# A change to a kernel

A Trainium2 kernel in raw Bass. Each change is traced through the code before it is run; then its result is given, and at the end why.

## The inputs

From the reference program:

~~~python
D_MODEL = 2048
BATCH = 1
SEQ = 256
DEPTH = 1
CHUNK = 64
PLE_DIM = 256
DN_HEADS = 16
DN_HEAD_DIM = 128
DN_WIDTH = DN_HEADS * DN_HEAD_DIM
SHORT_CONV = 4
CONV_CH = D_MODEL
CONV_KERNEL = 31
N_BRANCHES = 2
EPS = 1e-6
IN_SIZES = (3 * DN_WIDTH,
            DN_WIDTH,
            DN_HEADS,
            DN_HEADS,
            2 * CONV_CH,
            CONV_CH,
            N_BRANCHES * D_MODEL)
IN_COLS = sum(IN_SIZES)
N_HEADS = 16
QK_NOPE_DIM = 128
ROPE_DIM = 64
V_HEAD_DIM = 128
Q_LORA_RANK = 512
KV_LORA_RANK = 512
MLA_WIDTH = N_HEADS * V_HEAD_DIM
CONV_WIDTH = D_MODEL
CONV_K = 3
ROPE_THETA = 10000.0
RMS_EPS = 1e-6
BLOCK_Q = 128
IN_SPLIT = [
    Q_LORA_RANK,
    KV_LORA_RANK,
    ROPE_DIM,
    MLA_WIDTH,
    CONV_WIDTH,
    CONV_WIDTH,
    CONV_WIDTH,
    CONV_WIDTH,
    D_MODEL,
    D_MODEL,
]
IN_TOTAL = sum(IN_SPLIT)
_drawn_inputs = setup_inputs
def setup_inputs(seed=0):
    out = dict(first_inputs(seed))
    for name, value in second_inputs(seed + 1).items():
        if name != "x":
            out[name + "_2"] = value
    return out
def setup_inputs(seed=0):
    import zlib
    import numpy as np
    out = dict(_drawn_inputs(seed))
    spreads = {}
    factors = {'b_gate': 8.0,
     'b_dw': 2.892,
     'ln_b': 6.536,
     'pre_norm_g_2': 2.822,
     'q_a_norm_g_2': 8.0,
     'kv_a_norm_g_2': 8.0,
     'post_norm_g_2': 5.432}
    for name, (base, spread) in spreads.items():
        noise = np.random.default_rng([zlib.crc32(name.encode()), seed]).standard_normal(out[name].shape)
        drawn = base * np.exp(spread * noise) if base else spread * noise
        out[name] = __import__('jax').numpy.asarray(drawn.astype(out[name].dtype))
    for name, factor in factors.items():
        out[name] = (out[name] * factor).astype(out[name].dtype)
    return out
~~~

## The kernel

This version passes the check below. Parts that the changes do not touch are left out, as marked.

~~~python
from contextlib import ExitStack
import concourse.bass as bass
from concourse import mybir
ALU = mybir.AluOpType
ACT = mybir.ActivationFunctionType
AX = mybir.AxisListType
F32 = mybir.dt.float32
F32R = mybir.dt.float32r
I32 = mybir.dt.int32
P = 128
TOK = 256
TT = TOK // P
# ... lines 13 to 75 left out
OWN = ((8, 9, 10, (11, 14), 15, 16), (16, 18, 19, (20, 22), 23, 24), (24, 25, 26, (27, 29), 30, 31))
LN_TANH, LN_SILU, LN_HI, LN_LO = (12, 16, 20, 24), (13, 17, 21, 25), (14, 18, 22, 26), (15, 19, 23, 27)
OWN_SILU = [step[4] for step in OWN]
# ... lines 79 to 124 left out
    def wait(self, lag=0):
# ... lines 126 to 139 left out
def build_layer(nc, t, out):
# ... lines 141 to 165 left out
    with ctx:
# ... lines 167 to 298 left out
        X = ctx.enter_context(nc.psum_tensor("aux", [P, 4, NB], F32))
# ... lines 300 to 302 left out
        def used(ph, hl, i=0):
            return HL + ph.h0 + hl + 1 + i * ph.hn
        def freed(ph, bl, i=0):
# ... lines 306 to 384 left out
        def _(pool):
# ... lines 386 to 502 left out
            def columns_k(i, first):
                heads = bass.ds(i * GH, GH)
                inverse_norm(i, 2, 9, 1, 0.5)
                if not first:
# ... lines 507 to 517 left out
                pool.wait_ge(sem("oT_lo"), 2 * (d + 1))
# ... lines 519 to 618 left out
        def _(act):
# ... lines 620 to 743 left out
            def own(ph, hl, i, first):
                for n, (evac, _, pad, (_, conv_end), silu, back) in enumerate(OWN):
                    if hl == back + 1 and n < 2:
                        dst = (qtok, ktok)[n]
                        act.wait_ge(sem("tok_tr"), i * 3 + (n + 1))
                        if not first:
                            act.wait_ge(sem(("qT_tr", "kT_tr")[n]), i * 2)
                        c.inc(nc.scalar.copy(dst[:, 0].rearrange("p h d -> p (h d)"), X[:, 2]))
                        sig(nc.scalar.copy(dst[:, 1].rearrange("p h d -> p (h d)"), X[:, 3]), "tok_ready", i * 2 + (n + 1))
                        sig(A(cy[:].rearrange("p h n -> p (h n)"), dst[:].rearrange("p t h d -> p (t h d)"), ACT.Square),
                            "qk_sq", i * 2 + (n + 1))
                for n, (evac, _, pad, (_, conv_end), silu, back) in enumerate(OWN):
                    if hl == evac:
                        if n or not first:
                            act.wait_ge(sem("ch_tr"), i * 3 + n)
                        act.wait_ge(w_used, used(ph, 8 * n + 7, i))
                        for x in range(TT):
                            nc.scalar.copy(praw[:, x], acc[:, n % 2, x]).then_inc(acc_free[n % 2], 1)
                    if hl == pad:
                        act.wait_ge(sem("ch_tr"), i * 3 + (n + 1))
                        act.wait_ge(sem("conv4_done"), i * 3 + (n + 1))
                        b = OWN_BANKS[n]
                        c.inc(nc.scalar.copy(cpad[:, 0:2, SHORT - 1:], X[:, b].rearrange("p (a b) -> p a b", a=2)))
                        sig(nc.scalar.copy(cpad[:, 2:4, SHORT - 1:], X[:, b + 1].rearrange("p (a b) -> p a b", a=2)),
                            "cpad_ready", i * 3 + (n + 1))
                    if hl == silu:
                        act.wait_ge(sem("conv4_done"), i * 3 + (n + 2))
                        if n or not first:
                            act.wait_ge(sem("tok_tr"), i * 3 + n)
                        sig(A(cth[:].rearrange("p t n -> p (t n)"), cy[:].rearrange("p h n -> p (h n)"), ACT.Tanh, scale=0.5),
                            "cth_ready", i * 3 + (n + 1))
# ... lines 775 to 788 left out
                    sig(nc.scalar.copy(dst[:, x].rearrange("p h d -> p (h d)"), X[:, banks[x]]), name, dv(per, at + x + 1))
            def delta(hl, dv):
                if hl == 1:
                    bank_copies(kT, (0, 1), "kT_tr", dv, "kT_ready")
                if hl == 2:
                    for x in range(TT):
                        act.wait_ge(sem("decay_done"), dv(2, x + 1))
                        sig(A(decT[:, x].rearrange("p h i -> p (h i)"), X[:, x], ACT.Exp), "decT_ready", dv(2, x + 1))
                if hl == 4:
                    bank_copies(qT, (0, 1), "qT_tr", dv, "qT_ready")
                if hl == 5:
                    bank_copies(tinv, (2, 3), "tinv_tr", dv, "tinv_ready")
                if hl == 16:
                    bank_copies(us, (0, 1), "uw_done", dv, "uw_ready", 4)
                    bank_copies(wT, (2, 3), "uw_done", dv, "uw_ready", 4, 2)
                if hl in (18, 20, 22, 24):
                    n = (hl - 18) // 2
                    x, rows = n // 2, slice(n % 2 * SEQ_CHUNK, (n % 2 + 1) * SEQ_CHUNK)
                    act.wait_ge(sem("o_done"), dv(4, n + 1))
                    sig(nc.scalar.copy(otok[rows, x].rearrange("p h d -> p (h d)"), X[rows, 1]), "o_ready", dv(4, n + 1))
                if hl == 25:
                    sig(A(xs[:].rearrange("p t h d -> p (t h d)"), otok[:].rearrange("p t h d -> p (t h d)"), ACT.Square), "o_sq", dv(2, 1))
                if hl == 27:
                    act.wait_ge(sem("o_rstd"), dv(1, 1))
                    for x in range(TT):
                        for h in range(GH):
                            ins = A(otok[:, x, h], otok[:, x, h], ACT.Copy, scale=dcol[:, 10, x, h:h + 1])
                            if (x, h) != (TT - 1, GH - 1):
                                c.inc(ins)
                    sig(ins, "o_sq", dv(2, 2))
                if hl == 30:
                    act.wait_ge(sem("oT_tr"), dv(1, 1))
                    for q in range(2):
                        sig(A(oh[:, 2 * q:2 * q + 2], X[:, q].rearrange("p (a b) -> p a b", a=2), ACT.Copy, scale=pc2[:, R2_DN:R2_DN + 1]),
                            "oT_hi", dv(2, q + 1))
            ph = PH["QKVZ"]
            def ln_values(q):
                act.wait_ge(sem("ln_norm"), q + 1)
                if q:
                    act.wait_ge(sem("ln_lo"), q)
                for a in range(CT):
                    kt = CT * q + a
                    ins = A(lnt[:, a], y[:, kt], ACT.Tanh, scale=lnh[:, kt, 0:1], bias=lnh[:, kt, 1:2])
                    if a < CT - 1:
                        c.inc(ins)
                    else:
                        ins.then_inc(sem("ln_value"), 1)
            for hl in range(ph.hn):
                if hl in OWN_SILU:
                    own(ph, hl, 0, True)
                ahead(ph, hl)
                if hl < 4:
                    z_steps_end(hl)
                if hl not in OWN_SILU:
                    own(ph, hl, 0, True)
                if hl == 2:
                    act.wait_ge(sem("mean_done"), 1)
                    sig(nc.scalar.copy(rows[:], X[:, 0, 0:TOK]), "rows_ready", 1)
                if hl == 11:
                    act.wait_ge(sem("rstd_rows"), 1)
                    act.wait_ge(sem("ln_centered"), NJ)
                    sig(nc.scalar.copy(rows[:], X[:, 1, 0:TOK]), "rows_ready", 2)
                if 4 <= hl < 4 + NJ:
                    q = hl - 4
                    act.wait_ge(sem("ln_centered"), q + 1)
                    if q:
                        act.wait_ge(sem("ln_sq_used"), q)
                    sig(A(lnsq[:].rearrange("p a b -> p (a b)"), y[:, CT * q:CT * (q + 1)].rearrange("p a b -> p (a b)"), ACT.Square), "ln_sq", q + 1)
                if hl in LN_TANH:
                    ln_values(LN_TANH.index(hl))
                if hl in LN_HI:
                    q = LN_HI.index(hl)
                    act.wait_ge(sem("ln_out"), q + 1)
                    if q:
                        act.wait_ge(sem("uT_out"), 32 * q)
                    sig(nc.scalar.copy(luh[:].rearrange("p a b -> p (a b)"), lnt[:].rearrange("p a b -> p (a b)")), "ln_hi", q + 1)
            values(0)
            z_tanh(ph, 0)
            act.wait_ge(sem("uT_out"), 32 * NJ)
            c.restart()
# ... lines 869 to 880 stand in the diff
            dv = lambda per, n: (NJ - 1) * per + n
            ph = PH["YB"]
            for hl in range(ph.hn):
                ahead(ph, hl)
                delta(hl, dv)
            def transposed_hi(banks, dst, tr, tr_value, name, value, scale):
                act.wait_ge(sem(tr), tr_value)
                for q in range(2):
                    sig(A(dst(q), X[:, banks[q]].rearrange("p (a b) -> p a b", a=2), ACT.Copy, scale=scale), name, value - 1 + q)
            def merged_hi(dst, j, base):
                transposed_hi((0, 1), lambda q: dst[:, CT * j + 2 * q:CT * j + 2 * q + 2],
                              "m_tr", base + j + 1, "m_hi", 2 * (base + j) + 2, 0.5)
            ph = PH["YA"]
            for hl in range(ph.hn):
                ahead(ph, hl)
                if at_block(hl, 2) is not None:
                    merged_hi(r2h, at_block(hl, 2), OP_M)
            def evac_square(dst, ssq, scratch, ph, bl, i, scale=lambda x: 1.0):
                s = (ph.b0 + bl) % 2
                act.wait_ge(w_used, used(ph, 8 * bl + 7, i))
                for x in range(TT):
                    c.link(A(dst(x), acc[:, s, x], ACT.Copy, scale=scale(x)))
                for x in range(TT):
                    A(scratch(x), dst(x), ACT.Square, accum_out=ssq(x)).then_inc(acc_free[s], 1)
                act.wait_ge(acc_free[s], freed(ph, bl, i))
            act.wait_ge(sem("p_tr"), 1)
            sig(nc.scalar.copy(pTh[:].rearrange("p a b -> p (a b)"), X[:, 2]), "p_hi", 1)
            ph = PH["MIX"]
            def mix_block(j):
                evac_square(lambda x: mix[:, x, j * NB:(j + 1) * NB], lambda x: stat[:, 16 + NJ * x + j:17 + NJ * x + j],
                            lambda x: e[:, x, 0:NB], ph, j, 0)
            for hl in range(ph.hn):
                ahead(ph, hl)
                if hl == 2:
                    merged_hi(r2h, NJ - 1, OP_M)
                if at_block(hl, 0) is not None:
                    mix_block(at_block(hl, 0))
            mix_block(NJ - 1)
            ph = PH["PLEP"]
            for hl in range(ph.hn):
                ahead(ph, hl)
                if hl % 2:
                    act.wait_ge(w_used, used(ph, hl))
                    for s in range(2):
                        for x in range(TT):
                            nc.scalar.copy(e[:, x, (hl - 1 + s) * NB:(hl + s) * NB], acc[:, s, x]).then_inc(acc_free[s], 1)
            def stationary_block(dst, j, base, scale=lambda kt: 1.0):
                act.wait_ge(sem("op_tr"), base - OP_X1 + j + 1)
                bank0 = 2 * (j % 2)
                for q in range(2):
                    for a in range(2):
                        kt = CT * j + 2 * q + a
                        ins = A(dst[:, kt], X[:, bank0 + q, a * TOK:(a + 1) * TOK], ACT.Copy, scale=scale(kt))
                        if a == 0:
                            c.inc(ins)
                    sig(ins, "op_hi", 2 * (base + j) + q + 1)
            for j in range(NJ):
                stationary_block(r1h, j, OP_X1)
                if j < 2:
                    ahead(PH["PLEG"], j)
            ph = PH["PLEG"]
            def ple_gate(j):
                half_tanh(pth, j % 2, used(ph, 8 * j + 7), "tanh_ready")
            def ple_squares(j):
                act.wait_ge(sem("ple_gated"), j + 1)
                for x in range(TT):
                    sig(A(pth[:, x], e[:, x, j * NB:(j + 1) * NB], ACT.Square, accum_out=stat[:, 24 + NJ * x + j:25 + NJ * x + j]),
                        "row_sq", ROWS_X + 2 * j + x + 1)
            act.wait_ge(sem("p_hi"), 1)
            for hl in range(ph.hn):
                if hl >= 2:
                    ahead(ph, hl)
                if at_block(hl, 0) is not None:
                    ple_gate(at_block(hl, 0))
                if at_block(hl, 1) is not None:
                    ple_squares(at_block(hl, 1))
            ple_gate(NJ - 1)
            ple_squares(NJ - 1)
            for j in range(NJ):
                stationary_block(r2h, j, OP_H2, lambda kt: pc[:, kt, R_GPRE2:R_GPRE2 + 1])
# ... lines 961 to 1076 left out
        def _(dve):
# ... lines 1078 to 1190 left out
            def conv_steps(steps, slot, first, last):
                n, m = len(steps), last - first + 1
                if first <= slot <= last:
                    for k, a, i in steps[n * (slot - first) // m:n * (slot - first + 1) // m]:
# ... lines 1195 to 1247 left out
            def own(ph, hl, i):
                if hl == 0:
                    for n in range(3):
                        c.link(V.tensor_copy(wq4[:, n], pc[:, bass.ds(i * GH, GH), R_SC + SHORT * n:R_SC + SHORT * (n + 1)]))
                for n, (_, _, _, (conv, conv_end), silu, back) in enumerate(OWN):
                    if hl == conv:
                        dve.wait_ge(sem("cpad_ready"), i * 3 + (n + 1))
                    if conv <= hl <= conv_end:
                        steps, m = [(k, h) for k in range(SHORT) for h in range(GH)], conv_end - conv + 1
                        for k, h in steps[16 * (hl - conv) // m:16 * (hl - conv + 1) // m]:
                            c.wait(GH - 1)
                            win, w = cpad[:, h, k:k + TOK], wq4[:, n, h, k:k + 1]
                            if k == 0:
                                c.inc(V.tensor_scalar(cy[:, h], win, w, None, ALU.mult))
                            else:
                                c.inc(V.scalar_tensor_tensor(cy[:, h], win, w, cy[:, h], ALU.mult, ALU.add))
                    if hl == conv_end:
                        c.wait()
                        dve.sem_inc(sem("conv4_done"), 1)
                    if hl == silu:
                        dve.wait_ge(sem("cth_ready"), i * 3 + (n + 1))
                        sig(V.scalar_tensor_tensor(flat(cth), flat(cth), 1.0, flat(cy), ALU.add, ALU.mult), "s_ready", i * 3 + (n + 1))
                    if hl == back + 2 and n < 2:
                        dve.wait_ge(sem("qk_sq"), i * 2 + (n + 1))
                        sig(V.tensor_reduce(col(8 + n), cy[:].rearrange("p a n -> p (a n)").rearrange("p (m d) -> p m d", d=DK), AX.X, ALU.add),
                            "qk_square", i * 2 + (n + 1))
                if hl == 31:
                    dve.wait_ge(sem("cols_ready"), i + 1)
                    c.link(V.tensor_tensor(th(ktok), th(ktok), over(col(2), DK), ALU.mult))
                    c.link(V.tensor_tensor(th(kb), th(ktok), over(col(3), DK), ALU.mult))
                    dve.sem_inc(sem("kb_ready"), 1)
            def z_silu(ph, i):
                dve.wait_ge(sem("tanh_ready"), i + (TANH_Z + 1))
                gated(lambda x: sz[:, x].rearrange("p h d -> p (h d)"), lambda x: cth[:, x], 1, used(ph, 31, i), freed(ph, 3, i))
            def delta(hl, dv):
                if hl == 0:
                    sig(V.tensor_tensor(th(gm), rep(tri_incl[:], TC2), over(col(7), P), ALU.mult), "gm_ready", dv(1, 1))
                if hl == 2:
                    c.link(V.tensor_tensor(th(qtok), th(qtok), over(col(0), DK), ALU.mult))
                    sig(V.tensor_tensor(th(qd), th(qtok), over(col(1), DK), ALU.mult), "q_scaled", dv(1, 1))
                if hl == 8:
                    c.inc(V.tensor_tensor(th(kbe), th(ktok), over(col(4), DK), ALU.mult))
                if hl == 10:
                    sig(V.tensor_tensor(th(ke), th(ktok), over(col(5), DK), ALU.mult), "k_scaled", dv(1, 1))
                    c.wait()
                if hl == 1:
                    dve.wait_ge(sem("kbT_tr"), dv(1, 1))
                    sig(V.tensor_copy(th(kbT), banks(2)), "kbT_ready", dv(1, 1))
                if hl == 3:
                    dve.wait_ge(sem("B_done"), dv(1, 1))
                    dve.wait_ge(sem("decT_ready"), dv(2, 2))
                    sig(V.tensor_tensor(th(bf), banks(2), th(decT), ALU.mult), "bf_ready", dv(1, 1))
                    c.inc(V.tensor_tensor(th(decT), th(decT), rep(tri_incl[:], TC2), ALU.mult))
                    c.link(V.tensor_tensor(th(xs), th(bf), rep(m1u[:], TC2), ALU.mult))
                    sig(V.tensor_tensor(th(uinv), rep(ident[:], TC2), th(xs), ALU.subtract), "uinv_ready", dv(1, 1))
                if hl == 4:
                    dve.wait_ge(sem("qdT_tr"), dv(1, 1))
                    sig(V.tensor_copy(th(qdT), banks(2)), "qdT_ready", dv(1, 1))
                if hl == 5:
                    dve.wait_ge(sem("qk_done"), dv(1, 1))
                    sig(V.tensor_tensor(th(qkT), banks(0), th(decT), ALU.mult), "qkT_ready", dv(1, 1))
                for l in range(LEVELS):
                    if hl == 6 + 2 * l:
                        dve.wait_ge(sem("lx_done"), dv(LEVELS, l + 1))
                        sig(V.tensor_tensor(th(xs), banks(0), rep(lvl[:, l, :], TC2), ALU.mult), "xs_ready", dv(LEVELS, l + 1))
                    if hl == 7 + 2 * l:
                        dve.wait_ge(sem("ly_done"), dv(LEVELS, l + 1))
                        s = 4 << l
                        late = lambda ap: ap.rearrange("p t h (b s) -> p (t h b) s", s=s)[:, :, s // 2:]
                        early = lambda ap: ap.rearrange("p t h (b s) -> p (t h b) s", s=s)[:, :, 0:s // 2]
                        bank4 = lambda b: X[:, b:b + 2].rearrange("p t (h d) -> p t h d", h=GH)
                        ins = V.tensor_tensor(late(uinv[:]), late(uinv[:]), late(bank4(0)), ALU.subtract)
                        if l < LEVELS - 1:
                            c.inc(ins)
                            ins = V.tensor_tensor(early(tinv[:]), early(tinv[:]), early(bank4(2)), ALU.subtract)
                        sig(ins, "inv_ready", dv(LEVELS, l + 1))
                        c.wait()
                for n in range(NCH):
                    x, rows = n // 2, slice(n % 2 * SEQ_CHUNK, (n % 2 + 1) * SEQ_CHUNK)
                    if hl == 17 + 2 * n and n:
                        dve.wait_ge(sem("scan_done"), dv(SCAN, 2 * n))
                        v = us[rows, x].rearrange("p h d -> p (h d)")
                        sig(V.tensor_tensor(v, v, X[rows, 0], ALU.subtract), "scan_ready", dv(SCAN, 2 * n))
                    if hl == 18 + 2 * n and n < NCH - 1:
                        dve.wait_ge(sem("scan_done"), dv(SCAN, 2 * n + 1))
                        if n == 0:
                            sig(V.tensor_copy(state[:].rearrange("p h d -> p (h d)"), X[:, 0]), "scan_ready", dv(SCAN, 1))
                        else:
                            for h in range(GH):
                                ins = V.scalar_tensor_tensor(state[:, h], state[:, h], degl[:, x, n % 2, h:h + 1],
                                                             X[:, 0, h * DK:(h + 1) * DK], ALU.mult, ALU.add)
                                if h < GH - 1:
                                    c.inc(ins)
                            sig(ins, "scan_ready", dv(SCAN, 2 * n + 1))
                            c.wait()
                if hl == 25:
                    dve.wait_ge(sem("o_sq"), dv(2, 1))
                    sig(V.tensor_reduce(col(11), th(xs), AX.X, ALU.add), "o_square", dv(1, 1))
                if hl == 28:
                    dve.wait_ge(sem("o_sq"), dv(2, 2))
                    sig(V.tensor_tensor(th(otok), th(otok), th(sz), ALU.mult), "o_gated", dv(1, 1))
                if hl == 31:
                    for q in range(2):
                        dve.wait_ge(sem("oT_hi"), dv(2, q + 1))
                        sig(V.scalar_tensor_tensor(ol[:, 2 * q:2 * q + 2], X[:, q].rearrange("p (a b) -> p a b", a=2), pc2[:, R2_DN:R2_DN + 1],
                                                   oh[:, 2 * q:2 * q + 2].bitcast(F32), ALU.mult, ALU.subtract), "oT_lo", dv(2, q + 1))
            dve.wait_ge(sem("gate_out"), 32 * NJ)
            c.link(V.memset(cpad[:, :, 0:SHORT - 1], 0.0))
            dve.sem_inc(sem("conv4_done"), 1)
            q4 = lambda tile, q: tile[:, CT * q:CT * (q + 1)]
            for hl in range(ph.hn):
                if hl in OWN_SILU:
                    own(ph, hl, 0)
                ahead(ph, hl)
                if hl == 1:
                    z_gate(NJ - 1)
                if hl not in OWN_SILU:
                    own(ph, hl, 0)
                if hl == 8:
                    dve.wait_ge(sem("ln_sq_used"), NJ)
                    sig(V.tensor_copy(var[:], X[:, 0:TT, 0]), "square_ready", SQ_LN)
                if hl == 9:
                    dve.wait_ge(sem("rstd_ready"), RSTD_LN)
                    for x in range(TT):
                        c.inc(V.tensor_scalar(rdiag[:, x], ident[:], var[:, x:x + 1], float(D), ALU.mult, ALU.mult))
                    c.wait()
                    dve.sem_inc(sem("rdiag_ready"), 1)
                if hl in LN_SILU:
                    q = LN_SILU.index(hl)
                    dve.wait_ge(sem("ln_value"), 2 * (q + 1))
                    sig(V.scalar_tensor_tensor(lnt[:], lnt[:], 1.0, lnsq[:], ALU.add, ALU.mult), "ln_silu", q + 1)
                if hl in LN_LO:
                    q = LN_LO.index(hl)
                    dve.wait_ge(sem("ln_hi"), q + 1)
                    sig(V.tensor_tensor(lul[:], lnt[:], luh[:].bitcast(F32), ALU.subtract), "ln_lo", q + 1)
            z_silu(ph, 0)
            c.restart()
# ... lines 1385 to 1395 stand in the diff
            ph = PH["YB"]
            dv = lambda per, n: (NJ - 1) * per + n
            def branch_b(j):
                dve.wait_ge(sem(f"tile_landed{j % 2}"), 16 * (j // 2 + 1))
                gated(lambda x: gy[:, x, j * NB:(j + 1) * NB], lambda x: gth[j % 2][:, x].rearrange("p h d -> p (h d)"),
                      j % 2, used(ph, 8 * j + 7), freed(ph, j))
                dve.sem_inc(sem("gy_ready"), 1)
            for hl in range(ph.hn):
                ahead(ph, hl)
                delta(hl, dv)
                if hl and hl % 8 == 0:
                    branch_b(hl // 8 - 1)
            branch_b(NJ - 1)
            def merge(j):
                dve.wait_ge(sem(f"tile_landed{j % 2}"), 16 * (j // 2) + 48)
                gated(lambda x: mtmp[:, x], lambda x: gth[j % 2][:, x].rearrange("p h d -> p (h d)"), j % 2,
                      used(PH["YA"], 8 * j + 7), freed(PH["YA"], j))
                sig(V.tensor_tensor(mtmp, mtmp, gy[:, :, j * NB:(j + 1) * NB], ALU.add), "m_ready", OP_M + j + 1)
            def merged_lo(hi, lo, j, base):
                for q in range(2):
                    dve.wait_ge(sem("m_hi"), 2 * (base + j) + q + 1)
                    kt = slice(CT * j + 2 * q, CT * j + 2 * q + 2)
                    sig(V.scalar_tensor_tensor(lo[:, kt], X[:, q].rearrange("p (a b) -> p a b", a=2), 0.5,
                                               hi[:, kt].bitcast(F32), ALU.mult, ALU.subtract), "m_lo", 2 * (base + j) + q + 1)
            ph = PH["YA"]
            for hl in range(ph.hn):
                ahead(ph, hl)
                if at_block(hl, 0) is not None:
                    merge(at_block(hl, 0))
                if at_block(hl, 2) is not None:
                    merged_lo(r2h, r2l, at_block(hl, 2), OP_M)
            dve.wait_ge(sem("p_hi"), 1)
            sig(V.tensor_tensor(flat(pTl), X[:, 2], flat(pTh).bitcast(F32), ALU.subtract), "p_lo", 1)
            ph = PH["MIX"]
            def mix_gain(j):
                js = slice(j * NB, (j + 1) * NB)
                dve.wait_ge(acc_free[j % 2], freed(PH["MIX"], j))
                c.link(V.tensor_tensor(mix[:, :, js], mix[:, :, js], rep(gpost[:, js], TT), ALU.mult))
            dve.wait_ge(sem("gains_landed"), 32)
            for hl in range(ph.hn):
                ahead(ph, hl)
                if hl == 0:
                    merge(NJ - 1)
                if hl == 2:
                    merged_lo(r2h, r2l, NJ - 1, OP_M)
                if at_block(hl, 1) is not None:
                    mix_gain(at_block(hl, 1))
            squares = lambda k: stat[:, k:k + TT * NJ].rearrange("p (t j) -> p t j", t=TT)
            dve.wait_ge(acc_free[1], freed(ph, NJ - 1))
            sig(V.tensor_reduce(stat[:, 4:6], squares(16), AX.X, ALU.add), "square_ready", SQ_MIX)
            mix_gain(NJ - 1)
            ph = PH["PLEP"]
            for hl in range(ph.hn):
                ahead(ph, hl)
            dve.wait_ge(sem("rstd_ready"), RSTD_MIX)
            def lo_block(hi, lo, j, gain, base):
                for q in range(2):
                    sig(stationary_lo(hi, lo, CT * j + 2 * q, X[:, 2 * (j % 2) + q], gain, "op_hi", 2 * (base + j) + q + 1),
                        "op_lo", 2 * (base + j) + q + 1)
            for j in range(NJ):
                js = slice(j * NB, (j + 1) * NB)
                dve.wait_ge(sem(f"tile_landed{j % 2}"), 64 + 16 * (j // 2 + 1))
                c.inc(V.scalar_tensor_tensor(mix[:, 0, js], mix[:, 0, js], stat[:, 6:7], xres[:, j % 2, 0], ALU.mult, ALU.add))
                sig(V.scalar_tensor_tensor(mix[:, 1, js], mix[:, 1, js], stat[:, 7:8], xres[:, j % 2, 1], ALU.mult, ALU.add), "op_ready", j + 1)
                if j:
                    lo_block(r1h, r1l, j - 1, lambda kt: 1.0, OP_X1)
                if j in (1, 2):
                    ahead(PH["PLEG"], j - 1)
            lo_block(r1h, r1l, NJ - 1, lambda kt: 1.0, OP_X1)
            ph = PH["PLEG"]
            def ple(j):
                js = slice(j * NB, (j + 1) * NB)
                dve.wait_ge(sem("tanh_ready"), TANH_PLE + j + 1)
                for x in range(TT):
                    V.scalar_tensor_tensor(e[:, x, js], pth[:, x], 1.0, e[:, x, js], ALU.add, ALU.mult).then_inc(acc_free[j % 2], 1)
                dve.wait_ge(acc_free[j % 2], freed(ph, j))
                dve.sem_inc(sem("ple_gated"), 1)
            gained = lambda j: e[:, :, j * NB:(j + 1) * NB] if j < NJ - 1 else xres[:, 0]
            def ple_gain(j):
                js = slice(j * NB, (j + 1) * NB)
# ... lines 1476 to 1669 left out
        def _(pe):
# ... lines 1671 to 1766 left out
            def own(ph, hl, i):
                for n, (_, to_channels, _, _, _, back) in enumerate(OWN):
                    if hl == to_channels:
                        pe.wait_ge(acc_free[n % 2], freed(ph, n, i))
                        if n == 1:
                            pe.wait_ge(sem("tok_ready"), i * 2 + 1)
                        channels_first(cols(praw), OWN_BANKS[n]).then_inc(sem("ch_tr"), 1)
                    if hl == back:
                        pe.wait_ge(sem("s_ready"), i * 3 + (n + 1))
                        pf = cth[:].rearrange("p a b -> p (a b)")
                        for x in range(TT):
                            for h in range(GH):
                                ins = T.transpose(X[:, 2 + x, h * DK:(h + 1) * DK], pf[:, h * TOK + x * P:h * TOK + (x + 1) * P], ident[:])
                        ins.then_inc(sem("tok_tr"), 1)
# ... lines 1781 to 1793 left out
                    pe.wait_ge(sem("kb_ready"), dv(1, 1))
# ... lines 1795 to 1870 left out
            for hl in range(ph.hn):
# ... lines 1872 to 1892 left out
                own(ph, hl, 0)
            with pe.Fori(1, NJ) as i:
                dv = lambda per, n: i * per + (n - per)
                for hl in range(ph.hn):
# ... lines 1897 to 1903 left out
                    own(ph, hl, i)
# ... lines 1905 to 2100 left out
~~~

## The check

Each version is built for the chip and then run in the instruction-level simulator with its race detector on. The run must end, and the outputs must be finite and agree with the reference within bounds. A version can fail by a data race, a semaphore race, a deadlock, NaN or inf, wrong values, a read of memory that it has not written, or a refusal by the build. The simulator fills memory that was never written with NaN and refuses most reads of bytes that still belong to an earlier tile. The race detector takes semaphore waits and drains, with what follows from them, as order. Queue order serves between TensorE's matmuls and transposes, except in the row-tile case below; on another engine it does not order a compute instruction's write after an earlier compute instruction's read, whatever the distance. It also counts as data races, when nothing orders them, two engines on one PSUM bank and 32-partition quadrant, reads included; two matmuls from different row tiles of one tiling mode into one bank and quadrant; and two Pool instructions in which different Q7 cores both read or both write the same 16 partitions, the cores being counted from each operand's start partition. A wait on an engine's compute instruction covers its earlier compute instructions. Most reads of SBUF or PSUM bytes last written under another tensor's name are refused, padding included.

## Change 1, to the kernel above

~~~diff
--- before.py
+++ after.py
@@ -869,12 +869,9 @@
             with act.Fori(1, NJ) as i:
                 dv = lambda per, n: i * per + (n - per)
                 for hl in range(ph.hn):
-                    if hl in OWN_SILU:
-                        own(ph, hl, i, False)
                     ahead(ph, hl, i)
                     delta(hl, dv)
-                    if hl not in OWN_SILU:
-                        own(ph, hl, i, False)
+                    own(ph, hl, i, False)
                 values(i)
                 z_tanh(ph, i)
                 c.restart()
@@ -1385,11 +1382,12 @@
             with dve.Fori(1, NJ) as i:
                 dv = lambda per, n: i * per + (n - per)
                 for hl in range(ph.hn):
-                    if hl in OWN_SILU:
+                    first = hl >= OWN_SILU[2]
+                    if first:
                         own(ph, hl, i)
                     ahead(ph, hl, i)
                     delta(hl, dv)
-                    if hl not in OWN_SILU:
+                    if not first:
                         own(ph, hl, i)
                 z_silu(ph, i)
                 c.restart()
~~~

### Trace

1. Hunk 1, ACT loop over i = 1..NJ-1: `own` moves behind `ahead` and `delta` at slots 15, 23 and 30. It touches cth, cy, `conv4_done`, `tok_tr` and `cth_ready`, beside the slot 30 copies of X banks 0 and 1 (`oT_tr`, `oT_hi`).
Hunk 2, DVE loop: `first = hl >= 30`. At 15 and 23 `own` moves behind `delta`. At 30 it stays first. At 31 it moves ahead of `ahead` and `delta`, touching ktok, kb, `cols_ready` and `kb_ready` beside `oT_lo` and the X bank 0/1 reads. No shape, operand or allocation changes.

2. ACT slots 15 and 23: the printed `delta` has no branch for either. The tanh now follows only `ahead`. It waits for `conv4_done` i*3+2 and i*3+3, raised by DVE at conv_end 14 and 22, before DVE reaches 15 and 23. That wait can be met.

3. DVE slot 15: `delta` runs level l=4 (7+8=15), waiting for `ly_done`; at 23 it is n=3, waiting for `scan_done` dv(SCAN, 6). Could PE need `s_ready` before giving those? PE's `own` asks for `s_ready` only at back = 16, 24 and 31, after slots 15 and 23. In trip 1 the values are 3+1=4 and 3+2=5. No cycle shows, and cth is still ordered by `cth_ready`.

4. ACT slot 30: `delta` first waits for `oT_tr` dv(1,1), then raises `oT_hi` twice, then does the tanh raising `cth_ready` i*3+3. Could PE be held before `oT_tr`? Its input is `o_gated`, raised by DVE at slot 28, before DVE waits for that `cth_ready` at 30. PE asks for s_ready only at 31. The chain closes forward, if the unseen oT transposes stand before PE slot 31's `own`.

5. DVE slot 31, deadlock question: `own` now waits for `cols_ready` i+1 before `oT_lo` is raised. Pool has `pool.wait_ge(sem("oT_lo"), 2 * (d + 1))`. If that wait stood before the `cols_ready` increment, DVE and Pool would block each other. The calls are left out. The printed part of `columns_k` needs the norm input from slot 26, so the printed lines establish no cycle.

6. DVE slot 31, memory: `own` writes ktok and kb; `delta` reads X banks 0,1 and oh, and writes ol. The buffers are disjoint. The c.link ops wait on one another, and `kb_ready` rises after them.

7. What did `kb_ready` cover before? The old order was `oT_lo` reads of X[:, 0] and X[:, 1], then ktok/kb, then `dve.sem_inc(sem("kb_ready"), 1)`. The last multiplies followed those reads on DVE, so the signal covered them, and through the `oT_hi` waits ACT's copies too. Now trip 1 raises kb_ready to 2 with both `V.scalar_tensor_tensor(ol..., X[:, q]...)` not yet issued.

8. The consumer: PE in trip 2 does `pe.wait_ge(sem("kb_ready"), dv(1, 1))`, value 2, then produces `kT_tr`, which ACT copies from banks (0, 1) at slot 1. So PE writes X banks 0 and 1 early in the next trip. ACT's slot 30 reads remain covered: oT_hi copies, then `cth_ready`, then `s_ready`, then PE slot 31. DVE's oT_lo reads are not, because `s_ready` comes from slot 30, before them.

9. Does another wait close it? z_silu's `acc_free` for block 3 is needed by PE only for that accumulator's next use, block 1 at slot 8. PE's slot 0 weight wait would cover the reads if it needed DVE's `ahead` of the new trip. If the halves are prepared with a lead, as the name suggests, that wait is met by an earlier `ahead`. In slot 31 `ahead` itself still precedes `delta`, so its increment does not cover the reads. The body of `ahead` and PE's slot order are left out. `oT_lo` is printed as awaited only by Pool.

10. Consequence: PE writing a bank while DVE reads it in the same quadrants is what the Trainium skill's PSUM page calls a collision, which the hardware does not arbitrate. Separate engine queues give no order. The same exposure stands after the last trip, where YB's `delta` starts with kb_ready = NJ.

11. Weighing: the waits of hunk 1 and slots 15/23 can be met. The lost cover of the `oT_lo` reads by `kb_ready` is the fault with printed support; the Pool cycle is a lesser possibility. The forecast is a data race on X banks 0/1 between PE's kT transposes and DVE's oT_lo reads, unless an unseen weight wait covers it.

Verdict before the run: it fails with a data race (chance of passing: 35 in 100).

### Result

The version failed with a data race.

~~~text
PsumBankConflict: PSUM bank conflict (core 0): PE WRITE(aux) and the earlier DVE READ(aux) both use PSUM bank 4, partitions 0-31, and nothing orders them: the earlier instruction is DVE instruction #963 and engine PE is only synchronized with DVE instructions through #961.
Prior Instruction I-5883 : DVE TensorScalarPtr wait:S[oT_hi]>=R[DVE_tmp_5797] out=[dt.float32r@ol_set:[[1024, 128], [1, 512]]] in=[dt.float32@aux_set:[[2048, 128], [1, 512]], dt.float32@pc2_set+8:[[9, 128], [1, 1]], dt.float32@oh_set:[[1024, 128], [1, 512]]] op0=AluOpType.mult reverse0=False op1=AluOpType.subtract reverse1=False apply_transpose=False is_tensor_scalar_addr=False is_scalar_tensor_tensor=True is_tensor_tensor_scan=False negate_second_output=False  update:S[oT_lo]++1
Current Instruction I-9426 :  PE Matmult wait:S[kb_ready]>=R[PE_PE___fori_9398_i_snap_9401] out=[dt.float32@aux_set:[[2048, 128], [1, 128]]] in=[dt.float32@ident_set:[[128, 128], [1, 128]], dt.float32@ktok_set:[[1024, 128], [1, 128]]] start_tensor_calc=True stop_tensor_calc=True is_transpose=True tile_size=(128, 128) tile_position=(0, 0) 
~~~

## Trying a fix

Steps 7 and 8 found it: the earlier read, DVE instruction #963 (I-5883), is an `oT_lo` op on aux; PE's I-9426 transposes ktok after `kb_ready`, synchronized with DVE only through #961. Slot 31's `own` must follow `delta` again; an equality test restores that and keeps slot 30 first.

~~~diff
--- before.py
+++ after.py
@@ -1383,5 +1383,5 @@
                 dv = lambda per, n: i * per + (n - per)
                 for hl in range(ph.hn):
-                    first = hl >= OWN_SILU[2]
+                    first = hl == OWN_SILU[2]
                     if first:
                         own(ph, hl, i)
~~~

With slot 31's `own` behind `delta`, `kb_ready` again rises after both bank reads, for PE's next trip and for YB. No count or allocation changes, and `oT_lo` no longer waits behind `cols_ready`. The ACT moves and DVE slots 15, 23 and 30 stay as changed; their waits look satisfiable. The remaining risk is a second ordering fault at those slots, hidden so far by this one or lying in left-out lines, which weighs little. Chance of passing: 88 in 100.

The patched version passed the check.

The run confirms that slot 31's original order removes the reported race and that hunk 1 and DVE slots 15 and 23 pass as moved; the patched version was not run on a chip. DVE slot 30, which the try lists among the changed slots, was not moved: `own` stands first there in the kernel, in change 1 and in the patch. It cures the fault by putting the reads back before `kb_ready`, and gives up the early `own` at slot 31. The same line serves the hand-over to YB, so no other printed place needs mending.

## Why change 1 failed

The check lets a wait on an engine's compute instruction cover that instruction and the earlier compute ones, so a signal raised before a read says nothing of it. Before the change, `delta` came first at slot 31, and the multiplies into ktok and kb stood between the bank reads and `kb_ready`.

A chip is exposed as well: by the Trainium skill's PSUM page, a TensorE write and a VectorE read in one bank and quadrant at once collide without arbitration, and the read may return wrong data.

The trace in hindsight. The cause was reached; steps 7 and 8 decided it. The count holds: one increment before the loop, so trip 1 raises `kb_ready` to 2, and `dv(1, 1)` in trip 2 is 2.

Step 9 rested on the left-out `ahead` and PE slot order; the message settles that doubt, since no unseen wait ordered the pair. Steps 4 and 5 also leaned on left-out PE and Pool lines. The Pool cycle of step 5 was not reported, and the patched version does not have that exposure, because its DVE issues `oT_lo` before the `cols_ready` wait at slot 31. The post-loop case in step 10 was not separately shown.

To carry over. When a block that ends in a semaphore increment is moved ahead of other work on its engine, list the reads and writes that used to precede the increment. For each, check whether work behind a wait on that increment conflicts with it, in the same bytes or, in PSUM, in the same bank and quadrant, and if so whether another wait still orders the two.
